# A change to a kernel

A Trainium2 kernel in Tile for eight cores. Each change is traced through the code before it is run; then its result is given, and at the end why.

## The inputs

From the reference program:

~~~python
D_MODEL = 2048
BATCH = 1
SEQ = 512
DEPTH = 1
D_MIX = D_MODEL
GDN_DK = 128
GDN_DV = 128
GDN_HEADS = (D_MIX // 2) // GDN_DV
GDN_CHUNK = 64
CONV_K = 5
HGRN_DK = 128
HGRN_DV = 128
HGRN_HEADS = (D_MIX - GDN_HEADS * GDN_DV) // HGRN_DV
HGRN_CHUNK = 32
D_FF = -(-8 * D_MODEL // (3 * 256)) * 256
NORM_EPS = 1e-6
GA_QK = GDN_HEADS * GDN_DK
GA_V = GDN_HEADS * GDN_DV
GDN_CONV_CH = 2 * GA_QK + GA_V
HB_K = HGRN_HEADS * HGRN_DK
HB_V = HGRN_HEADS * HGRN_DV
SPLIT_SIZES = (GDN_CONV_CH, GA_V, 2 * GDN_HEADS, 2 * GDN_HEADS, HB_K, 2 * HB_K, HB_V, HB_V)
D_IN = GDN_CONV_CH + GA_V + 4 * GDN_HEADS + 3 * HB_K + 2 * HB_V
kernel_name = "hybrid_gdn_hgrn2_parallel_bidir_block"
_drawn_inputs = setup_float32
def setup_float32(seed: int = 0) -> dict:
    key = jax.random.key(0)
    ks = jax.random.split(key, 16)
    f32 = jnp.float32
    nrm = lambda k, shape, fan_in: jax.random.normal(k, shape, f32) * fan_in ** -0.5
    gain = lambda k, shape: 1.0 + 0.02 * jax.random.normal(k, shape, f32)
    dt = jnp.exp(jax.random.uniform(ks[5], (DEPTH, 2, GDN_HEADS), f32,
                                    np.log(1e-3).astype(np.float32), np.log(0.1).astype(np.float32)))
    return {
        "x": jax.random.normal(ks[0], (BATCH, SEQ, D_MODEL), f32),
        "norm1_w": gain(ks[1], (DEPTH, D_MODEL)),
        "w_in": nrm(ks[2], (DEPTH, D_MODEL, D_IN), D_MODEL),
        "conv_w": nrm(ks[3], (DEPTH, CONV_K, GDN_CONV_CH), CONV_K),
        "gdn_a_log": jnp.log(jax.random.uniform(ks[4], (DEPTH, 2, GDN_HEADS), f32, 1.0, 16.0)),
        "gdn_dt_bias": dt + jnp.log(-jnp.expm1(-dt)),
        "gdn_norm_w": gain(ks[6], (DEPTH, GDN_DV)),
        "hgrn_lb_logits": 0.1 * jax.random.normal(ks[7], (DEPTH + 1, 2, HB_K), f32),
        "hgrn_norm_w": gain(ks[8], (DEPTH, HGRN_DV)),
        "w_out": nrm(ks[9], (DEPTH, D_MIX, D_MODEL), D_MIX),
        "norm2_w": gain(ks[10], (DEPTH, D_MODEL)),
        "w_gate": nrm(ks[11], (DEPTH, D_MODEL, D_FF), D_MODEL),
        "w_up": nrm(ks[12], (DEPTH, D_MODEL, D_FF), D_MODEL),
        "w_down": nrm(ks[13], (DEPTH, D_FF, D_MODEL), D_FF),
        "norm_f_w": gain(ks[14], (D_MODEL,)),
    }
def setup_float32(seed=0):
    import zlib
    import numpy as np
    out = dict(_drawn_inputs(seed))
    spreads = {}
    factors = {'norm1_w': 3.558,
     'gdn_norm_w': 6.728,
     'hgrn_lb_logits': 21.883,
     'hgrn_norm_w': 58.236,
     'norm2_w': 11.806,
     'norm_f_w': 7.734}
    for name, (base, spread) in spreads.items():
        noise = np.random.default_rng([zlib.crc32(name.encode()), seed]).standard_normal(out[name].shape)
        drawn = base * np.exp(spread * noise) if base else spread * noise
        out[name] = __import__('jax').numpy.asarray(drawn.astype(out[name].dtype))
    for name, factor in factors.items():
        out[name] = (out[name] * factor).astype(out[name].dtype)
    return out
def setup_inputs():
    return {k: jnp.asarray(v).astype(jnp.bfloat16) for k, v in setup_float32(0).items()}
~~~

## The kernel

This version passes the check below. Parts that the changes do not touch are left out, as marked.

~~~python
import concourse.bass as bass
from concourse import mybir
BF = mybir.dt.bfloat16
F32 = mybir.dt.float32
U8 = mybir.dt.uint8
ALU = mybir.AluOpType
AF = mybir.ActivationFunctionType
AX = mybir.AxisListType
SH = ("core_a", "core_b", "hbm")
RG = [list(range(8))]
EPS = 1e-6
NEG = -1.0e30
def input_shard_spec():
    return {
        "w_out": (None, None, SH),
        "w_gate": (None, None, SH[:2]),
        "w_up": (None, None, SH[:2]),
        "w_down": (None, None, SH),
        "norm2_w": (None, SH),
        "norm_f_w": (SH,),
    }
def allgather(tc, out, in_, stream=None):
    with tc.collective(replica_groups=RG, shared_outs=[out], sems=1, stream=stream) as cc:
        (recv,) = cc.sems
        inc = cc.remote_dma_broadcast_einops(out, in_, remote_sem=recv, repeat="R p f -> S p R f")
        cc.wait_inc(recv, inc, acquire=[out])
def alltoall(tc, out, in_, stream=None):
    with tc.collective(replica_groups=RG, shared_outs=[out], sems=1, stream=stream) as cc:
        (recv,) = cc.sems
        inc = cc.remote_dma_broadcast_einops(out, in_, remote_sem=recv, rearrange="R p S f -> S p R f")
        cc.wait_inc(recv, inc, acquire=[out])
def kernel(tc, ins, outs):
    nc = tc.nc
    V, S, G, T, Q = nc.vector, nc.scalar, nc.gpsimd, nc.tensor, nc.sync
    from contextlib import ExitStack
    with ExitStack() as es:
        cp = es.enter_context(tc.sbuf_pool(name="cp", bufs=1))
        wk = es.enter_context(tc.sbuf_pool(name="wk", bufs=2))
        pp = es.enter_context(tc.psum_pool(name="pp", bufs=1))
        def mm():
            return pp.tile([128, 512], F32, tag="mm", bufs=2, name="mm")
        def after(a, b):
            tc.add_manual_dep(a.ins if hasattr(a, "ins") else a, (b.ins if hasattr(b, "ins") else b).name,
                              mybir.DependencyInfo(mybir.DependencyClass.NoSync, mybir.DependencyReason.DATA), reason="order")
        def qx(dt=F32):
            return pp.tile([128, 512 if dt == F32 else 1024], dt, tag="qx", bufs=1, name="qx")
        def hgp(dt=F32):
            return pp.tile([128, 512 if dt == F32 else 1024], dt, tag="acc", bufs=2, name="hgp")
        def sc(dt=F32):
            return pp.tile([128, 512 if dt == F32 else 1024], dt, tag="sc", bufs=3, name="sc")
        x = ins["x"]
        win = ins["w_in"]
        xs = [cp.tile([128, 2048], BF, name=f"xs{c}", tag=f"xs{c}") for c in range(4)]
        pr1 = cp.tile([16, 128], BF, name="pr1")
        S.dma_start(out=pr1[:], in_=ins["norm1_w"][0, :].rearrange("(k c) -> k c", c=128))
        for c in range(4):
            Q.dma_start(out=xs[c][:], in_=x[0, c * 128:(c + 1) * 128, :])
        spid = Q.partition_id()
        vpid = V.partition_id()
        spar = spid % 2
        vpar = vpid % 2
        tpar = T.partition_id() % 2
        pr2 = cp.tile([32, 128], BF, name="pr2")
        V.memset(pr2[:], 0.0)
        wA = cp.tile([128, 3, 16, 128], BF, name="wA", tag="wA")
        wB = [cp.tile([128, 16, 128], BF, name=f"wB{g}", tag=f"wB{g}") for g in range(5)]
        wZ = cp.tile([128, 16, 128], BF, name="wZ", tag="wZ")
        wba = cp.tile([128, 16, 32], BF, name="wba")
        def load_cols(dst, base, g):
            Q.dma_start(out=dst, in_=win[0, :, bass.ds(spid * 128 + (base + g * 1024), 128)]
                        .rearrange("(k p) c -> p k c", p=128))
        Q.dma_start(out=pr2[0:15, :], in_=ins["conv_w"][0].rearrange("t (g h) -> (t g) h", g=3)[:, bass.ds(spid * 128, 128)])
        for l in range(2):
            Q.dma_start(out=pr2[15 + 2 * l:17 + 2 * l, :], in_=ins["hgrn_lb_logits"][l, :, bass.ds(spid * 128, 128)])
        Q.dma_start(out=pr2[19:20, :], in_=ins["gdn_norm_w"][0:1, :])
        Q.dma_start(out=pr2[20:21, :], in_=ins["hgrn_norm_w"][0:1, :])
        Q.dma_start(out=pr2[21:23, :], in_=ins["norm2_w"][0, :].rearrange("(k c) -> k c", c=128))
        load_cols(wA[:, 1], 0, 1)
        Q.dma_start(out=wba[:], in_=win[0, :, 4096:4128].rearrange("(k p) c -> p k c", p=128))
        adt = cp.tile([128, 2, 2], BF, name="adt")
        Q.dma_start(out=adt[:, 0, :], in_=ins["gdn_a_log"][0, :, bass.ds(spid, 1)].rearrange("d o -> o d").broadcast_to([128, 2]))
        Q.dma_start(out=adt[:, 1, :], in_=ins["gdn_dt_bias"][0, :, bass.ds(spid, 1)].rearrange("d o -> o d").broadcast_to([128, 2]))
        load_cols(wA[:, 2], 0, 2)
        for g in (1, 2, 0):
            load_cols(wB[g][:], 4128, g)
        load_cols(wA[:, 0], 0, 0)
        load_cols(wZ[:], 0, 3)
        for g in (3, 4):
            load_cols(wB[g][:], 4128, g)
        nfw = cp.tile([128, 256], BF, name="nfw")
        Q.dma_start(out=nfw[:], in_=ins["norm_f_w"][:].rearrange("(o c) -> o c", o=1).broadcast_to([128, 256]))
        wo = cp.tile([128, 16, 256], BF, name="wo", tag="wo")
        for h in range(2):
            Q.dma_start(out=wo[:, h * 8:h * 8 + 8, :],
                        in_=ins["w_out"][0, h * 1024:(h + 1) * 1024, :].rearrange("(k p) c -> p k c", p=128))
        xsh = cp.tile([128, 4, 256], BF, name="xsh")
        Q.dma_start(out=xsh[:], in_=x[0, :, bass.ds(spid * 256, 256)].rearrange("(c p) d -> p c d", p=128))
        wg = cp.tile([128, 16, 640], BF, name="wg", tag="wg")
        for h in range(4):
            Q.dma_start(out=wg[:, h * 4:h * 4 + 4, :], in_=ins["w_gate"][0, h * 512:h * 512 + 512, bass.ds(spar * 640, 640)].rearrange("(k p) c -> p k c", p=128))
        wdr = ins["w_down"][0].rearrange("(i q) c -> q i c", q=1408)
        epst = cp.tile([128, 3], F32, name="epst")
        V.memset(epst[:, 0:1], EPS)
        V.memset(epst[:, 1:2], 4 * EPS)
        V.memset(epst[:, 2:3], 128.0 * EPS * EPS)
        dm0 = cp.tile([128, 1], F32, name="dm0")
        S.activation(out=dm0[:], in_=epst[:, 0:1], func=AF.Sqrt)
        phalf = cp.tile([128, 4], F32, name="phalf")
        V.memset(phalf[:], 0.5)
        onesq = cp.tile([128, 128], BF, name="onesq")
        V.memset(onesq[:], 1.0)
        idf = cp.tile([128, 128], F32, name="idf")
        V.memset(idf[:], 1.0)
        G.affine_select(out=idf[:], in_=idf[:], pattern=[[1, 128]], compare_op=ALU.is_equal, fill=0.0, base=0, channel_multiplier=-1)
        idb = cp.tile([128, 128], BF, name="idb")
        G.tensor_copy(idb[:], idf[:])
        onesf = cp.tile([128, 128], F32, name="onesf")
        V.memset(onesf[:], 1.0)
        onesb = cp.tile([128, 1], BF, name="onesb")
        V.memset(onesb[:], 1.0)
        ones128 = cp.tile([128, 1], BF, name="ones128")
        V.memset(ones128[:], 128.0)
        tri = cp.tile([128, 2, 128], F32, name="tri")
        G.affine_select(out=tri[:, 0, :], in_=onesf[:], pattern=[[1, 128]], compare_op=ALU.is_ge, fill=0.0, base=0, channel_multiplier=-1)
        G.affine_select(out=tri[:, 1, :], in_=onesf[:], pattern=[[-1, 128]], compare_op=ALU.is_ge, fill=0.0, base=0, channel_multiplier=1)
        trb = cp.tile([128, 2, 128], BF, name="trb")
        G.tensor_copy(trb[:], tri[:])
        nmask = cp.tile([128, 2, 128], F32, name="nmask")
        G.tensor_scalar(out=nmask[:], in0=tri[:], scalar1=-NEG, scalar2=NEG, op0=ALU.mult, op1=ALU.add)
        levu = cp.tile([128, 7, 128], U8, name="levu")
        blk = cp.tile([128, 7, 128], BF, name="blk")
# ... lines 132 to 137 left out
        G.tensor_tensor(out=levu[:, 0, :], in0=blk[:, 0, :], in1=idb[:], op=ALU.subtract)
        G.tensor_tensor(out=levu[:, 1:7, :], in0=blk[:, 1:7, :], in1=blk[:, 0:6, :], op=ALU.subtract)
        def rsa(out, in_, scale, e=0):
            S.activation(out=out, in_=in_, func=AF.Sqrt, scale=scale, bias=epst[:, e:e + 1])
            V.reciprocal(out=out, in_=out)
        wz = cp.tile([128, 512], BF, name="wz", tag="Lt")
        V.memset(wz[:], 0.0)
        wps_ = mm()
        def warm(n, order=None):
            for i in range(n):
                m_ = T.matmul(wps_[:, 0:448], wz[:, 0:128], wz[:, 0:448], start=True, stop=True)
                if i == 0 and order is not None:
                    after(m_, order)
# ... lines 151 to 153 left out
        hTs = cp.tile([128, 16, 512], BF, name="hTs", tag="hT")
        def hT(k):
            return hTs[:, k, :]
        ssp = cp.tile([128, 4, 2], F32, name="ssp")
        rst = cp.tile([128, 4], F32, name="rst")
        tps = [hgp(BF), hgp(BF), sc(BF), sc(BF), sc(BF),
               pp.tile([128, 1024], BF, tag="mm", bufs=2, name="mmb"), qx(BF)]
        def tr(kk, c, order=None):
            for k2 in range(2):
                m_ = T.transpose(tps[kk][:, k2 * 512 + c * 128:k2 * 512 + (c + 1) * 128], xs[c][:, (kk * 2 + k2) * 128:(kk * 2 + k2 + 1) * 128], idb[:])
                if order is not None:
                    after(m_, order)
            return m_
        evs = []
        def ev(kk):
            for k2 in range(2):
                k = kk * 2 + k2
                src = tps[kk][:, k2 * 512:(k2 + 1) * 512]
                if k % 8 in (1, 4, 7):
                    evs.append(S.activation(out=hT(k), in_=src, func=AF.Copy, scale=n1[:, k:k + 1]))
                    if len(evs) > 1:
                        after(evs[-1], evs[-2])
                else:
                    V.tensor_scalar(out=hT(k), in0=src, scalar1=n1[:, k:k + 1], scalar2=None, op0=ALU.mult)
        junk = cp.tile([128, 2, 2048], BF, name="junk", tag="ag2")
        n1 = cp.tile([128, 16], F32, name="n1")
        pT = cp.tile([128, 32], F32, name="pT")
        chain = {}
        def seq(e, ins_):
            if e in chain:
                after(ins_, chain[e])
            chain[e] = ins_
            return ins_
        def sqr(c):
            n_ = 1088 if c == 3 else 1280
            seq("A", S.activation(out=junk[:, c % 2, 0:n_], in_=xs[c][:, 0:n_], func=AF.Square, accum_out=ssp[:, c, 0:1]))
        def stt(c):
            n_ = 1088 if c == 3 else 1280
            junk2 = wk.tile([128, 1024], BF, name="junk2", tag="f2", bufs=2)
            seq("V", V.scalar_tensor_tensor(out=junk2[:, 0:2048 - n_], in0=xs[c][:, n_:2048], scalar=1.0, in1=xs[c][:, n_:2048], op0=ALU.mult, op1=ALU.mult, accum_out=ssp[:, c, 1:2]))
        def add(c):
            seq("V", V.tensor_tensor(out=rst[:, c:c + 1], in0=ssp[:, c, 0:1], in1=ssp[:, c, 1:2], op=ALU.add))
            seq("A", S.activation(out=rst[:, c:c + 1], in_=rst[:, c:c + 1], func=AF.Sqrt, scale=1.0 / 2048, bias=epst[:, 0:1]))
        def rcp(c):
            seq("V", V.reciprocal(out=rst[:, c:c + 1], in_=rst[:, c:c + 1]))
        def scl(c, n=1):
            for h in range(n):
                xv = xs[c][:, h * 2048 // n:(h + 1) * 2048 // n]
                seq("V", V.tensor_scalar(out=xv, in0=xv, scalar1=rst[:, c:c + 1], scalar2=None, op0=ALU.mult))
            for kk in range(7):
                seq("T", tr(kk, c, chain.get("T")))
            warm((3, 4, 0, 0)[c], chain["T"])
        sqr(0); stt(0); add(0); sqr(1); stt(1); rcp(0); scl(0); add(1)
        sqr(2); stt(2); rcp(1); scl(1); add(2)
        sqr(3); stt(3); rcp(2); add(3); scl(2)
        seq("A", S.copy(out=n1[:], in_=p1[:, 0:16]))
        seq("T", T.transpose(p1[:, 64:96], pr2[:], idb[0:32, 0:32]))
# ... lines 211 to 213 left out
        dg = cp.tile([128, 10, 128], BF, name="dg", tag="wd1")
        pTh = cp.tile([128, 15], F32, name="pTh")
        G.tensor_scalar(out=pTh[:], in0=pT[:, 0:15], scalar1=0.5, scalar2=None, op0=ALU.mult)
# ... lines 217 to 221 left out
        for kk in range(8):
            ev(kk)
            if kk == 3:
                tps.append(hgp(BF))
                for c in range(4):
                    tr(7, c, m_)
# ... lines 228 to 231 left out
        def proj(w):
            ps = mm()
            for k in range(16):
                T.matmul(ps[:], w(k), hT(k), start=(k == 0), stop=(k == 15))
            return ps
        def split(x, shape, name):
            h = cp.tile([128, 2] + shape, BF, name=name)
            V.tensor_copy(h[:, 0], x)
            V.tensor_tensor(out=h[:, 1], in0=x, in1=h[:, 0], op=ALU.subtract)
            return h
        def rowbcast(ps, col, rhs):
            for j in range(2):
                T.matmul(ps, col(j).broadcast_to([128, 128]), rhs, start=(j == 0), stop=(j == 1))
        hw = pT[:, 19:21]
        n2 = pT[:, 21:23]
        qkvp = cp.tile([128, 3, 516], BF, name="qkvp", tag="qkvp")
        V.memset(qkvp[:, :, 0:2], 0.0)
        V.memset(qkvp[:, :, 514:516], 0.0)
        qs = cp.tile([128, 3, 512], BF, name="qs")
        def conv(g, ps, al):
# ... lines 252 to 260 left out
            else:
                cps = cp.tile([128, 512], F32, name=f"cv{g}", tag="xs2")
                V.tensor_scalar(out=cps[:], in0=qkvp[:, g, 0:512], scalar1=pTh[:, g:g + 1], scalar2=None, op0=ALU.mult)
                for t in range(1, 5):
                    pr_ = wk.tile([128, 512], F32, name="pr_", tag="f2", bufs=2)
                    V.tensor_scalar(out=pr_[:], in0=qkvp[:, g, t:t + 512], scalar1=pTh[:, t * 3 + g:t * 3 + g + 1], scalar2=None, op0=ALU.mult)
                    G.tensor_tensor(out=cps[:], in0=cps[:], in1=pr_[:], op=ALU.add)
            return cps
        def silu(g, cps, order=None):
            sg = wk.tile([128, 512], F32, name="sg", tag="f2", bufs=2)
            t_ = S.activation(out=sg[:], in_=cps[:], func=AF.Tanh)
            if order is not None:
                after(t_, order)
            V.scalar_tensor_tensor(out=qs[:, g, :], in0=sg[:], scalar=1.0, in1=cps[:], op0=ALU.add, op1=ALU.mult)
        def sumsq(g, al):
            sq = wk.tile([128, 512], BF, name="sq", tag="b1", bufs=2)
            V.tensor_tensor(out=sq[:], in0=qs[:, g, :], in1=qs[:, g, :], op=ALU.mult)
            sp = al()
            for c in range(4):
                T.matmul(sp[:, c:c + 1], sq[:, c * 128:(c + 1) * 128], onesb[:], start=True, stop=True)
            return sp
        bar = cp.tile([128, 4, 4], F32, name="bar")
        V.tensor_copy(bar[:], bap[:, 0:128].rearrange("p (c t h) -> p t h c", c=4, h=8)[:, :, bass.ds(vpid, 1), :].rearrange("p t o c -> p t (o c)"))
        beta = cp.tile([128, 2, 4], F32, name="beta")
        S.activation(out=beta[:], in_=bar[:, 0:2, :], func=AF.Tanh, scale=0.5)
        V.tensor_scalar(out=beta[:], in0=beta[:], scalar1=0.5, scalar2=0.5, op0=ALU.mult, op1=ALU.add)
        dtb = cp.tile([128, 2], F32, name="dtb")
        V.tensor_copy(dtb[:], adt[:, 1, :])
        ar = cp.tile([128, 2, 4], F32, name="ar")
        V.tensor_tensor(out=ar[:], in0=bar[:, 2:4, :], in1=dtb[:].unsqueeze(2).broadcast_to([128, 2, 4]), op=ALU.add)
        ab = cp.tile([128, 2, 4], F32, name="ab")
        V.scalar_tensor_tensor(out=ab[:], in0=ar[:], scalar=-1.0, in1=ar[:], op0=ALU.mult, op1=ALU.max)
        nea = cp.tile([128, 2], F32, name="nea")
        after(S.activation(out=nea[:], in_=adt[:, 0, :], func=AF.Exp), evs[-1])
        V.tensor_scalar(out=nea[:], in0=nea[:], scalar1=-1.0, scalar2=None, op0=ALU.mult)
        S.activation(out=ab[:], in_=ab[:], func=AF.Exp, scale=-1.0)
        S.activation(out=ab[:], in_=ab[:], func=AF.Ln, bias=1.0)
        gg = cp.tile([128, 2, 4], F32, name="gg")
        V.scalar_tensor_tensor(out=gg[:], in0=ar[:], scalar=0.0, in1=ab[:], op0=ALU.max, op1=ALU.add)
        V.tensor_tensor(out=gg[:], in0=gg[:], in1=nea[:].unsqueeze(2).broadcast_to([128, 2, 4]), op=ALU.mult)
        Gcp = sc()
        for d in range(2):
            T.matmul(Gcp[:, d * 4:d * 4 + 4], tri[:, d, :], gg[:, d, :], start=True, stop=True)
        Gc = cp.tile([128, 2, 4], F32, name="Gc")
# ... lines 305 to 307 left out
        ke = cp.tile([128, 4], F32, name="ke")
        V.tensor_scalar(out=ke[:], in0=ssk[:, 0:4], scalar1=EPS, scalar2=None, op0=ALU.add)
        rk2 = cp.tile([128, 4], F32, name="rk2")
        V.reciprocal(out=rk2[:], in_=ke[:])
        s1 = cp.tile([128, 2, 4], F32, name="s1")
        V.tensor_tensor(out=s1[:], in0=beta[:], in1=rk2[:].unsqueeze(1).broadcast_to([128, 2, 4]), op=ALU.mult)
        ns1 = cp.tile([128, 2, 4], F32, name="ns1")
        V.tensor_scalar(out=ns1[:], in0=s1[:], scalar1=-1.0, scalar2=None, op0=ALU.mult)
        rki = cp.tile([128, 4], F32, name="rki")
        G.tensor_tensor(out=rki[:], in0=ke[:], in1=phalf[:], op=ALU.pow)
        DT = cp.tile([128, 2, 4, 128], F32, name="DT", tag="xs1")
        gbe = cp.tile([128, 2, 512], BF, name="gbe", tag="xs0")
        GT = cp.tile([128, 2, 4], F32, name="GT")
        gb = []
        ggh = split(gg[:], [2, 4], "ggh")
        for d in range(2):
            gb.append(sc())
            for c in range(4):
                rowbcast(gb[d][:, c * 128:(c + 1) * 128], lambda j: ggh[:, j, d, c:c + 1], trb[:, d, :])
# ... lines 327 to 329 left out
        gam = cp.tile([128, 2, 4], F32, name="gam")
        egt = cp.tile([128, 2, 4], F32, name="egt")
        gl = cp.tile([128, 2, 4], F32, name="gl")
        for d in range(2):
            V.tensor_copy(GT[:, d, :], gb[d][:].rearrange("p (c r) -> p c r", c=4)[:, :, 127 if d == 0 else 0])
            S.activation(out=gbe[:, d, :], in_=gb[d][:], func=AF.Exp)
        S.activation(out=gam[:], in_=Gc[:], func=AF.Exp)
        V.tensor_tensor(out=egt[:], in0=GT[:], in1=Gc[:], op=ALU.subtract)
        S.activation(out=egt[:], in_=egt[:], func=AF.Exp)
        S.activation(out=gl[:], in_=GT[:], func=AF.Exp)
# ... lines 340 to 343 left out
        nLt = cp.tile([128, 2, 4, 128], BF, name="nLt", tag="Lt")
        Y = cp.tile([128, 2, 4, 128], BF, name="Y")
        X = cp.tile([128, 2, 4, 128], BF, name="X", tag="X")
# ... lines 347 to 357 left out
        ttb = cp.tile([128, 3, 4, 128], BF, name="ttb")
        G.memset(ttb[:], 0.0)
        for i in range(1, 7):
# ... lines 361 to 363 left out
            for d in range(2):
                tps_ = sc()
                tl.append(tps_)
                hx = slice(0, m) if d == 0 else slice(m, 2 * m)
                for c in range(4):
                    T.matmul(tps_[:, c * 64:(c + 1) * 64].rearrange("p (b e) -> p b e", b=nb), nLt[:, d, c, :], X[:, d, c, :].rearrange("p (b e) -> p b e", b=nb)[:, :, hx], start=True, stop=True)
            for d in range(2):
                tps_ = tl[d]
                tt = ttb[:, (2 * i + d) % 3]
                h = slice(0, m) if d == 0 else slice(m, 2 * m)
                h2 = slice(m, 2 * m) if d == 0 else slice(0, m)
                ttv = tt.rearrange("p c (b e) -> p c b e", b=nb)[:, :, :, h]
                tts.append(S.copy(out=ttv, in_=tps_[:, 0:256].rearrange("p (c b e) -> p c b e", c=4, b=nb)))
                ups = sc()
                uv = ups[:].rearrange("p (w c b e) -> p w c b e", w=2, c=4, b=nb)
# ... lines 379 to 384 left out
                def mk(hh):
                    return levu[:, i, :].rearrange("p (b e) -> p b e", b=nb)[:, :, hh].unsqueeze(1).broadcast_to([128, 4, nb, m])
# ... lines 387 to 390 left out
        lbp = cp.tile([128, 2], F32, name="lbp")
        V.tensor_tensor(out=lbp[:], in0=pT[:, 15:17], in1=pT[:, 17:19], op=ALU.subtract)
        after(S.activation(out=lbp[:], in_=lbp[:], func=AF.Tanh, scale=0.5), evs[-1])
        fc = cp.tile([128, 2], F32, name="fc")
        V.tensor_scalar(out=fc[:], in0=lbp[:], scalar1=-0.25, scalar2=0.25, op0=ALU.mult, op1=ALU.add)
        fa = cp.tile([128, 2], F32, name="fa")
        V.tensor_scalar(out=fa[:], in0=lbp[:], scalar1=0.25, scalar2=0.75, op0=ALU.mult, op1=ALU.add)
        nfc = cp.tile([128, 2], F32, name="nfc")
        V.tensor_scalar(out=nfc[:], in0=fc[:], scalar1=-1.0, scalar2=None, op0=ALU.mult)
        ft = cp.tile([128, 2, 512], F32, name="ft", tag="xs3")
        W = cp.tile([128, 4, 512], BF, name="W", tag="W")
        for d in range(2):
            fr = proj(lambda k, d=d: wB[1 + d][:, k, :])
            th = wk.tile([128, 512], F32, name="th", tag="f1", bufs=4)
            S.activation(out=th[:], in_=fr[:], func=AF.Tanh, scale=0.5)
            V.tensor_scalar(out=ft[:, d, :], in0=th[:], scalar1=fc[:, d:d + 1], scalar2=fa[:, d:d + 1], op0=ALU.mult, op1=ALU.add)
            S.activation(out=W[:, 3 * d, :], in_=th[:], func=AF.Identity, scale=nfc[:, d:d + 1], bias=fc[:, d:d + 1])
        qr = proj(lambda k: wB[0][:, k, :])
        th = wk.tile([128, 512], F32, name="th", tag="f1", bufs=4)
        S.activation(out=th[:], in_=qr[:], func=AF.Tanh, scale=0.5)
        qh = cp.tile([128, 512], BF, name="qh")
        V.scalar_tensor_tensor(out=qh[:], in0=th[:], scalar=1.0, in1=qr[:], op0=ALU.add, op1=ALU.mult)
        kfb = cp.tile([128, 512], BF, name="kfb")
        G.tensor_tensor(out=kfb[:], in0=W[:, 0, :], in1=W[:, 3, :], op=ALU.add)
        V.tensor_tensor(out=W[:, 2, :], in0=qh[:], in1=ft[:, 0, :], op=ALU.mult)
        G.tensor_tensor(out=W[:, 1, :], in0=qh[:], in1=ft[:, 1, :], op=ALU.mult)
        tot = [ft]
        for i in range(7):
            n = 512 >> (i + 1)
            t = cp.tile([128, 2, n], F32, name=f"tot{i}", tag=f"tot{i}")
            pv = tot[-1][:].rearrange("p d (b e) -> p d b e", e=2)
            G.tensor_tensor(out=t[:], in0=pv[:, :, :, 0], in1=pv[:, :, :, 1], op=ALU.mult)
            tot.append(t)
        silu(2, cv2, tts[7])
        kvt_ps = qx(BF)
# ... lines 426 to 429 left out
        vt = cp.tile([128, 4, 128], BF, name="vt")
        for c in range(4):
            S.activation(out=vt[:, c, :], in_=kvt_ps[:, 512 + c * 128:512 + (c + 1) * 128], func=AF.Copy, scale=rki[:, c:c + 1])
        gk = cp.tile([128, 2, 4, 128], BF, name="gk", tag="gk")
        kt = cp.tile([128, 4, 128], BF, name="kt", tag="kh1")
        sge = cp.tile([128, 2, 4], F32, name="sge")
        V.tensor_tensor(out=sge[:], in0=s1[:], in1=egt[:], op=ALU.mult)
# ... lines 437 to 439 left out
        S.copy(out=kt[:], in_=ktp)
        nWT = cp.tile([128, 2, 4, 128], BF, name="nWT", tag="nWT")
        for d in range(2):
            wp = sc()
            for c in range(4):
                T.matmul(wp[:, c * 128:(c + 1) * 128], gk[:, d, c, :], Y[:, d, c, :], start=True, stop=True)
            S.activation(out=nWT[:, d], in_=wp[:].rearrange("p (c r) -> p c r", c=4), func=AF.Copy, scale=-1.0)
        Wv = cp.tile([128, 2, 4, 128], BF, name="Wv")
        Sb = cp.tile([128, 2, 4, 128], BF, name="Sb")
        for step in range(4):
            for d in range(2):
                c = step if d == 0 else 3 - step
                cn = c + 1 if d == 0 else c - 1
                wps = sc()
                T.matmul(wps[:, 0:128], Y[:, d, c, :], vt[:, c, :], start=True, stop=(step == 0))
                if step > 0:
                    T.matmul(wps[:, 0:128], nWT[:, d, c, :], Sb[:, d, c, :], start=False, stop=True)
                if step < 3:
                    wvd = wk.tile([128, 128], BF, name="wvd", tag="wvd", bufs=3)
                    S.activation(out=wvd[:], in_=wps[:, 0:128], func=AF.Copy, scale=sge[:, d, c:c + 1])
                S.activation(out=Wv[:, d, c, :], in_=wps[:, 0:128], func=AF.Copy, scale=s1[:, d, c:c + 1])
                if step < 3:
                    T.matmul(wps[:, 128:256], kt[:, c, :], wvd[:], start=True, stop=True)
                    if step == 0:
                        V.tensor_copy(Sb[:, d, cn, :], wps[:, 128:256])
                    else:
                        V.scalar_tensor_tensor(out=Sb[:, d, cn, :], in0=Sb[:, d, c, :], scalar=gl[:, d, c:c + 1], in1=wps[:, 128:256], op0=ALU.mult, op1=ALU.add)
        AT = cp.tile([128, 4, 128], BF, name="AT")
        lp = hgp()
# ... lines 469 to 471 left out
        V.tensor_tensor(out=AT[:], in0=lp[:].rearrange("p (c r) -> p c r", c=4), in1=idf[:].unsqueeze(1).broadcast_to([128, 4, 128]), op=ALU.mult)
        for i in range(7):
# ... lines 474 to 478 left out
                def half(a, h):
                    return a.rearrange("p (b h e) -> p b h e", h=2, e=m)[:, :, h, :]
# ... lines 481 to 488 left out
            if i < 6:
                V.tensor_tensor(out=Wv4[:, 2:4, :, 1, :], in0=Wv4[:, 2:4, :, 1, :], in1=tv[:, :, :, 0].unsqueeze(3).broadcast_to([128, 2, n2m, m]), op=ALU.mult)
            for t in range(2) if i < 6 else ():
                (V if t or i in (4, 5) else G).tensor_tensor(out=Wv4[:, t, :, 0, :], in0=Wv4[:, t, :, 0, :], in1=tv[:, t, :, 1].unsqueeze(2).broadcast_to([128, n2m, m]), op=ALU.mult)
            lv = lp[:].rearrange("p (c r) -> p c r", c=4)
            if i < 5:
                V.copy_predicated(out=AT[:], mask=levu[:, i, :].unsqueeze(1).broadcast_to([128, 4, 128]), data=lv)
            else:
                for b in range(0, 128, m):
                    o = b ^ m
# ... lines 499 to 503 left out
        sqq = cp.tile([128, 512], BF, name="sqq")
        S.activation(out=sqq[:], in_=qs[:, 0, :], func=AF.Square, scale=128.0 * EPS ** 0.5)
        qkp = qx()
        for c in range(4):
            cs = slice(c * 128, (c + 1) * 128)
            T.matmul(qkp[:, cs], qs[:, 1, cs], qs[:, 0, cs], start=True, stop=True)
        AqT = cp.tile([128, 2, 4, 128], BF, name="AqT")
        qd = cp.tile([128, 2, 4, 128], BF, name="qd", tag="qd")
# ... lines 512 to 515 left out
        for c in range(4):
            ops = []
            for d in range(2):
                ops.append((Wv[:, d, c, :], AqT[:, d, c, :]))
                if not ((d == 0 and c == 0) or (d == 1 and c == 3)):
                    ops.append((Sb[:, d, c, :], qd[:, d, c, :]))
            for n, (l, r) in enumerate(ops):
                T.matmul(oA[:, c * 128:(c + 1) * 128], l, r, start=(n == 0), stop=(n == len(ops) - 1))
        hpri.__exit__(None, None, None)
        zr = proj(lambda k: wZ[:, k, :])
        th = wk.tile([128, 512], F32, name="th", tag="f1", bufs=4)
        S.activation(out=th[:], in_=zr[:], func=AF.Tanh, scale=0.5)
        tl_ = S.activation(out=th[:], in_=th[:], func=AF.Copy, scale=0.5, bias=0.5)
        after(S.preload_act_table_set("natural_log_exp_and_others"), tl_)
        zs = cp.tile([128, 512], BF, name="zs")
        zc = wk.tile([128, 512], F32, name="zc", tag="f1", bufs=4)
        S.copy(out=zc[:], in_=zr[:])
        G.tensor_tensor(out=zs[:], in0=th[:], in1=zc[:], op=ALU.mult)
        yg0 = cp.tile([128, 8, 512], BF, name="yg0", tag="ag1")
        yg1 = cp.tile([128, 2, 8, 256], BF, name="yg1", tag="wd1")
        yy = cp.tile([128, 2, 512], BF, name="yy")
        sq = wk.tile([128, 512], BF, name="sqo", tag="b1", bufs=2)
        S.activation(out=sq[:], in_=oA[:], func=AF.Square)
        oz = wk.tile([128, 512], F32, name="oz", tag="f1", bufs=4)
        oc = wk.tile([128, 512], F32, name="oc", tag="f2", bufs=2)
        S.copy(out=oc[:], in_=oA[:])
        G.tensor_tensor(out=oz[:], in0=oc[:], in1=zs[:], op=ALU.mult)
# ... lines 543 to 545 left out
        lnv = wk.tile([128, 512], F32, name="lnv", tag="f1", bufs=4)
        rnv = wk.tile([128, 512], F32, name="rnv", tag="f1", bufs=4)
        S.activation(out=lnv[:], in_=sp[:], func=AF.Ln, scale=1.0 / 128, bias=epst[:, 2:3])
        S.activation(out=rnv[:], in_=lnv[:], func=AF.Exp, scale=-0.5)
        V.scalar_tensor_tensor(out=yy[:, 0, :], in0=oz[:], scalar=hw[:, 0:1], in1=rnv[:], op0=ALU.mult, op1=ALU.mult)
        allgather(tc, yg0[:], yy[:, 0, :])
# ... lines 552 to 555 left out
        vh = cp.tile([128, 4, 128], BF, name="vh")
        S.copy(out=vh[:], in_=ip[:].rearrange("p (c r) -> p c r", c=4))
        wu = [None] * 5
        def load_wu(f):
            Q.dma_start(out=wu[f][:], in_=ins["w_up"][0, :, bass.ds(spar * 640 + f * 128, 128)].rearrange("(k p) c -> p k c", p=128))
        for f, g in enumerate((1, 2, 0, 4, 3)):
            wu[f] = cp.tile([128, 16, 128], BF, name=f"wu{f}", tag=f"wB{g}")
            if f < 3:
                load_wu(f)
        wgS = cp.tile([128, 16, 128], BF, name="wgS", tag="wZ")
        Q.dma_start(out=wgS[:], in_=ins["w_gate"][0, :, 1280:1408].rearrange("(k p) c -> p k c", p=128))
        wuS = cp.tile([128, 16, 128], BF, name="wuS", tag="xs2")
        Q.dma_start(out=wuS[:], in_=ins["w_up"][0, :, 1280:1408].rearrange("(k p) c -> p k c", p=128))
        wd = [cp.tile([128, 3, 2, 4, 256], BF, name="wd0", tag="wA")]
        kd_ps = [hgp(BF), sc(BF)]
        khs = [cp.tile([128, 3, 128], BF, name="kh0", tag="Lt"), cp.tile([128, 3, 128], BF, name="kh1", tag="kh1")]
        hps = [hgp(), hgp()]
        Hb = [cp.tile([128, 3, 128], BF, name="Hb0", tag="Hb0"), cp.tile([128, 3, 128], BF, name="Hb1", tag="Hb1")]
# ... lines 574 to 576 left out
        WS = cp.tile([128, 2, 3, 128], BF, name="WS", tag="xs0")
        tt_ = tot[7]
        for d, w0 in ((0, 256), (1, 0)):
            src = W[:, 2 - d, w0:w0 + 256].rearrange("p (a b) -> p a b", a=2)
            e_ = V if d else G
            e_.tensor_tensor(out=WS[:, d, 0:2], in0=src, in1=tt_[:, d, 1:3].unsqueeze(2).broadcast_to([128, 2, 128]), op=ALU.mult)
            e_.tensor_scalar(out=WS[:, d, 2], in0=WS[:, d, 1 - d], scalar1=tt_[:, d, 1 + d:2 + d], scalar2=None, op0=ALU.mult)
        S.copy(out=khs[0][:], in_=kd_ps[0][:, 0:384].rearrange("p (c r) -> p c r", c=3))
        V.tensor_copy(out=khs[1][:], in_=kd_ps[1][:, 0:384].rearrange("p (c r) -> p c r", c=3))
# ... lines 586 to 588 left out
        S.copy(out=Hb[0][:], in_=hps[0][:, 0:384].rearrange("p (c r) -> p c r", c=3))
        V.tensor_copy(out=Hb[1][:], in_=hps[1][:, 0:384].rearrange("p (c r) -> p c r", c=3))
        oB = [hgp(), hgp()]
        F, B_ = Hb
# ... lines 593 to 602 left out
        ge = wk.tile([128, 512], F32, name="ge", tag="f1", bufs=4)
        gs = cp.tile([128, 512], F32, name="gs")
        def sig(hs, order=None):
            V.tensor_scalar(out=ge[:, hs], in0=gr[:, hs], scalar1=-80.0, scalar2=None, op0=ALU.max)
            e_ = S.activation(out=ge[:, hs], in_=ge[:, hs], func=AF.Exp, scale=-1.0)
            if order is not None:
                after(e_, order)
            S.activation(out=ge[:, hs], in_=ge[:, hs], func=AF.Ln, bias=1.0)
            S.activation(out=gs[:, hs], in_=ge[:, hs], func=AF.Exp, scale=-1.0)
        sig(slice(0, 256))
        sq = wk.tile([128, 512], BF, name="sqo", tag="b1", bufs=2)
        oz = wk.tile([128, 512], F32, name="oz", tag="f1", bufs=4)
        sp = sc()
        lnv = wk.tile([128, 512], F32, name="lnv", tag="f1", bufs=4)
        rnv = wk.tile([128, 512], F32, name="rnv", tag="f1", bufs=4)
        hss = [slice(0, 256), slice(256, 512)]
        for hf, hs in enumerate(hss):
            S.activation(out=sq[:, hs], in_=oB[hf][:, 0:256], func=AF.Square)
            T.matmul(sp[:, hs], onesq[:], sq[:, hs], start=True, stop=True)
        with tc.collective(replica_groups=RG, shared_outs=[yg1[:]], sems=2) as cc:
            incs = []
            for hf, hs in enumerate(hss):
                if hf:
                    sig(hs, last_)
                V.tensor_tensor(out=oz[:, hs], in0=gs[:, hs], in1=oB[hf][:, 0:256], op=ALU.mult)
                S.activation(out=lnv[:, hs], in_=sp[:, hs], func=AF.Ln, scale=1.0 / 128, bias=epst[:, 1:2])
                last_ = S.activation(out=rnv[:, hs], in_=lnv[:, hs], func=AF.Exp, scale=-0.5)
                V.scalar_tensor_tensor(out=yy[:, 1, hs], in0=oz[:, hs], scalar=hw[:, 1:2], in1=rnv[:, hs], op0=ALU.mult, op1=ALU.mult)
                incs.append(cc.remote_dma_broadcast_einops(yg1[:, hf], yy[:, 1, hs], remote_sem=cc.sems[hf], repeat="R p f -> S p R f"))
            for hf in range(2):
                cc.wait_inc(cc.sems[hf], incs[hf], acquire=[yg1[:, hf]])
        h2s = cp.tile([128, 2, 2, 256], BF, name="h2s", tag="gk")
        x1b = cp.tile([128, 2, 512], BF, name="x1b", tag="nWT")
        ssq = sc()
        sqs = cp.tile([128, 2, 512], BF, name="sqs", tag="X")
        hg = cp.tile([128, 2, 2, 8, 256], BF, name="hg", tag="hT")
        ssg = cp.tile([128, 8, 4], F32, name="ssg")
        sst = cp.tile([128, 4], F32, name="sst")
# ... lines 641 to 649 left out
        def gate0(hf):
            for dt in range(2):
                for ps, w_ in ((g0, wg[:, :, 0:128]), (u0, wu[0][:])):
                    for r in range(8):
                        k = 2 * r + dt
                        m_ = T.matmul(ps[:, hf * 256:(hf + 1) * 256], w_[:, k, :], hg[:, hf, dt, r, :], start=(hf == 0 and k == 0), stop=(hf == 1 and k == 15), skip_group_check=True)
            return m_
        with tc.collective(replica_groups=RG, shared_outs=[hg[:], ssg[:]], sems=5, stream="x1") as cc:
            incs = []
            for hf in range(2):
                hs = slice(hf * 256, (hf + 1) * 256)
                for dt in range(2):
                    ds_ = slice(dt * 128, (dt + 1) * 128)
                    for k in range(8):
                        T.matmul(wps[dt][:, hs], wo[:, 8 + k, ds_], yg1[:, hf, k, :], start=False, stop=(hf == 1 and k == 7), skip_group_check=True)
                    if dt:
                        S.activation(out=h2s[:, hf, dt, :], in_=wps[dt][:, hs], func=AF.Copy, scale=n2[:, dt:dt + 1])
                    else:
                        V.tensor_scalar(out=h2s[:, hf, dt, :], in0=wps[dt][:, hs], scalar1=n2[:, dt:dt + 1], scalar2=None, op0=ALU.mult)
                    incs.append(cc.remote_dma_broadcast_einops(hg[:, hf, dt], h2s[:, hf, dt, :], remote_sem=cc.sems[hf * 2 + dt], repeat="R p f -> S p R f"))
            for dt in range(2):
                S.activation(out=sqs[:, dt, :], in_=wps[dt][:], func=AF.Square)
                V.tensor_copy(x1b[:, dt, :], wps[dt][:])
            for j in range(2):
                cc.wait_inc(cc.sems[j], incs[j], acquire=[hg[:, 0, j]])
            lastg = gate0(0)
            for c in range(4):
                for dt in range(2):
                    m_ = T.matmul(ssq[:, c:c + 1], sqs[:, dt, c * 128:(c + 1) * 128], onesb[:], start=(dt == 0), stop=(dt == 1))
                    if c == 0 and dt == 0:
                        after(m_, lastg)
            V.tensor_copy(sst[:], ssq[:, 0:4])
            inc = cc.remote_dma_broadcast_einops(ssg[:], sst[:], remote_sem=cc.sems[4], repeat="R p f -> S p R f")
            for j in range(2):
                cc.wait_inc(cc.sems[2 + j], incs[2 + j], acquire=[hg[:, 1, j]])
            cc.wait_inc(cc.sems[4], inc, acquire=[ssg[:]])
        gate0(1)
        r2 = cp.tile([128, 4], F32, name="r2")
        V.tensor_reduce(out=r2[:], in_=ssg[:].rearrange("p r c -> p c r"), axis=AX.X, op=ALU.add)
        S.activation(out=r2[:], in_=r2[:], func=AF.Ln, scale=1.0 / 2048, bias=epst[:, 0:1])
        S.activation(out=r2[:], in_=r2[:], func=AF.Exp, scale=-0.5)
        r2h = split(r2[:], [4], "r2h")
        r2p = hgp()
        for c in range(4):
            rowbcast(r2p[:, c * 128:(c + 1) * 128], lambda j: r2h[:, j, c:c + 1], idb[:])
        r2b = cp.tile([128, 512], F32, name="r2b")
        V.tensor_copy(r2b[:], r2p[:])
        wd.append(cp.tile([128, 5, 4, 256], BF, name="wd1", tag="wd1"))
        def load_wd0():
            V.tensor_copy(wd[0][0:1, :, :, 0, 0], hg[0:1, 1, 1, 0:6, 0].rearrange("p (a b) -> p a b", a=3))
            for f in range(3):
                for h in range(2):
                    Q.dma_start(out=wd[0][:, f, h], in_=wdr[h * 640 + f * 128:h * 640 + f * 128 + 128, :, :])
            for f in (3, 4):
                V.tensor_copy(wu[f][0:1, 0, 0:1], hg[0:1, 1, 1, 0:1, 0])
                load_wu(f)
        def load_wd1():
            V.tensor_copy(wd[1][0:1, :, 0, 0], ag[0][0:1, 0:5, 0])
            for f in range(5):
                r0 = f % 2 * 640 + (3 + f // 2) * 128 if f < 4 else 1280
                Q.dma_start(out=wd[1][:, f], in_=wdr[r0:r0 + 128, :, :])
        load_wd0()
        x1t = cp.tile([128, 4, 256], F32, name="x1t", tag="xs1")
        for h in range(2):
            xp = hgp(BF)
            for c2 in range(2):
                c = h * 2 + c2
                for dt in range(2):
                    T.transpose(xp[:, c2 * 256 + dt * 128:c2 * 256 + (dt + 1) * 128], x1b[:, dt, c * 128:(c + 1) * 128], idb[:])
            V.tensor_copy(x1t[:, 2 * h:2 * h + 2, :], xp[:, 0:512].rearrange("p (a b) -> p a b", a=2))
        act = cp.tile([128, 2, 512], BF, name="act")
        ag = [cp.tile([128, 8, 512], BF, name="ag0", tag="wo"), cp.tile([128, 8, 512], BF, name="ag1", tag="ag1"), cp.tile([128, 8, 512], BF, name="ag2", tag="ag2")]
        acc = [pp.tile([128, 2, 256], F32, tag="acc", bufs=2, name=f"acc{h}") for h in range(2)]
        ag5 = ag[2][:].rearrange("p r f -> p (r f)")[:, 0:2048].rearrange("p (r f) -> p r f", r=8)
        def gate_up(f):
            gp = sc() if f else g0
            if f < 5:
                up = mm() if f else u0
                if f:
                    for ps, w_ in ((gp, wg[:, :, f * 128:(f + 1) * 128]), (up, wu[f][:])):
                        for k in range(16):
                            T.matmul(ps[:].rearrange("p (a b) -> p a b", a=2), w_[:, k, :], hg[:, :, k % 2, k // 2, :], start=(k == 0), stop=(k == 15))
                n, g_, u, rb_ = 512, gp[:], up[:], r2b[:]
            else:
                for g, w_ in enumerate((wgS, wuS)):
                    for k in range(16):
                        T.matmul(gp[:, g * 256:(g + 1) * 256], w_[:, k, :], hg[:, bass.ds(tpar, 1), k % 2, k // 2, :], start=(g == 0 and k == 0), stop=(k == 15), skip_group_check=True)
                n, g_, u, rb_ = 256, gp[:, 0:256], gp[:, 256:512], r2b[:, bass.ds(vpar * 256, 256)]
            gsx = wk.tile([128, 512], F32, name="gsx", tag="f1", bufs=4)
            V.tensor_tensor(out=gsx[:, 0:n], in0=g_, in1=rb_, op=ALU.mult)
            sl = wk.tile([128, 512], F32, name="sl", tag="f2", bufs=2)
            S.activation(out=sl[:, 0:n], in_=gsx[:, 0:n], func=AF.Silu)
            V.tensor_tensor(out=act[:, f % 2, 0:n], in0=sl[:, 0:n], in1=u, op=ALU.mult)
            if f == 5:
                dm = wk.tile([64, 1], F32, name="dm", tag="r3")
                S.activation(out=dm[:], in_=sl[0:64, 0:1], func=AF.Sqrt, scale=0.0)
            allgather(tc, ag[f % 3][:] if f < 5 else ag5, act[:, f % 2, 0:n])
        def down(f, c):
            out = acc[c % 2][:, c // 2, :]
            if f < 5:
                for r in range(8):
                    w_ = wd[0][:, f, r % 2, r // 2, :] if f < 3 else wd[1][:, (f - 3) * 2 + r % 2, r // 2, :]
                    T.matmul(out, ag[f % 3][:, r, c * 128:(c + 1) * 128], w_, start=(f == 0 and r == 0 and c < 2), stop=False, skip_group_check=True)
            else:
                for i in range(4):
                    T.matmul(out, ag5[:, 2 * i + c // 2, c % 2 * 128:c % 2 * 128 + 128], wd[1][:, 4, i, :], start=False, stop=(i == 3), skip_group_check=True)
        for f in range(6):
            gate_up(f)
            if f == 1:
                load_wd1()
            if 0 < f < 4:
                for c in range(4):
                    down(f - 1, c)
        fgb = cp.tile([128, 4, 8, 260], BF, name="fgb", tag="wA")
        otb = cp.tile([128, 4, 8, 256], BF, name="otb", tag="wg")
        def last(c):
            down(5, c)
            x2 = wk.tile([128, 256], F32, name="x2", tag="f1", bufs=4)
            V.scalar_tensor_tensor(out=x2[:], in0=acc[c % 2][:, c // 2, :], scalar=r2[:, c:c + 1], in1=x1t[:, c, :], op0=ALU.mult, op1=ALU.add)
            pay = wk.tile([128, 260], BF, name="pay", tag="pay", bufs=4)
            sp3 = pay[:, 256:260].bitcast(F32)
            V.memset(sp3[:, 1:2], 0.0)
            sj = wk.tile([128, 256], BF, name="sj", tag="b1", bufs=2)
            S.activation(out=sj[:], in_=x2[:], func=AF.Square, accum_out=sp3[:, 0:1])
            V.tensor_tensor(out=pay[:, 0:256], in0=x2[:], in1=nfw[:], op=ALU.mult)
            return pay
        def fin(c):
            cs = slice(c * 128, (c + 1) * 128)
            fg = fgb[:, c]
            r3 = wk.tile([128, 1], F32, name="r3", tag="r3")
            V.tensor_reduce(out=r3[:], in_=fg[:, :, 256:260].bitcast(F32)[:, :, 0], axis=AX.X, op=ALU.add)
            rsa(r3[:], r3[:], 1.0 / 2048)
            ot = otb[:, c]
            orr = outs[0][0, cs, :].rearrange("p (a b) -> p a b", a=8)
            V.tensor_scalar(out=ot[:, 0:5], in0=fg[:, 0:5, 0:256], scalar1=r3[:, 0:1], scalar2=None, op0=ALU.mult)
            S.activation(out=ot[:, 5:8], in_=fg[:, 5:8, 0:256], func=AF.Copy, scale=r3[:, 0:1])
            Q.dma_start(out=orr, in_=ot)
        with tc.collective(replica_groups=RG, shared_outs=[fgb[:]], sems=4) as cc:
            incs = []
            def send(c):
                pay = last(c)
                incs.append(cc.remote_dma_broadcast_einops(fgb[:, c].bitcast(F32), pay[:].bitcast(F32), remote_sem=cc.sems[c], repeat="R p f -> S p R f"))
            for c in range(2):
                down(3, c)
                down(4, c)
            send(0)
            send(1)
            for c in (2, 3):
                down(3, c)
                down(4, c)
                send(c)
                if c == 2:
                    cc.wait_inc(cc.sems[0], incs[0], acquire=[fgb[:, 0]])
                    fin(0)
            for c in (1, 2, 3):
                cc.wait_inc(cc.sems[c], incs[c], acquire=[fgb[:, c]])
                fin(c)
~~~

## The check

Each version is built for the chip and then run in the instruction-level simulator with its race detector on. The run must end, and the outputs must be finite and agree with the reference within bounds. A version can fail by a data race, a semaphore race, a deadlock, NaN or inf, wrong values, a read of memory that it has not written, or a refusal by the build. The simulator fills memory that was never written with NaN and refuses most reads of bytes that still belong to an earlier tile. Tile gives a tile its slot at its first write; tiles of one tag take their slots in the order in which the code first writes them, while other ready work may be reordered; a deadlock over slots is found when the kernel is built. The race detector takes semaphore waits and drains, with what follows from them, as order. Queue order serves between TensorE's matmuls and transposes, except in the row-tile case below; on another engine it does not order a compute instruction's write after an earlier compute instruction's read, whatever the distance. It also counts as data races, when nothing orders them, two engines on one PSUM bank and 32-partition quadrant, reads included; two matmuls from different row tiles of one tiling mode into one bank and quadrant; and two Pool instructions in which different Q7 cores both read or both write the same 16 partitions, the cores being counted from each operand's start partition. A wait on an engine's compute instruction covers its earlier compute instructions. Most reads of SBUF or PSUM bytes last written under another tensor's name are refused, padding included.

## Change 1, to the kernel above

~~~diff
--- before.py
+++ after.py
@@ -1,5 +1,6 @@
 import concourse.bass as bass
 from concourse import mybir
+from concourse.libnrt import PhysicalAddress, get_dma_mask_from_physical, logical_to_physical_core_id
 BF = mybir.dt.bfloat16
 F32 = mybir.dt.float32
 U8 = mybir.dt.uint8
@@ -761,6 +762,7 @@
                 for c in range(4):
                     down(f - 1, c)
         fgb = cp.tile([128, 4, 8, 260], BF, name="fgb", tag="wA")
+        G.memset(fgb[:], 0.0)
         otb = cp.tile([128, 4, 8, 256], BF, name="otb", tag="wg")
         def last(c):
             down(5, c)
@@ -785,13 +787,16 @@
             S.activation(out=ot[:, 5:8], in_=fg[:, 5:8, 0:256], func=AF.Copy, scale=r3[:, 0:1])
             Q.dma_start(out=orr, in_=ot)
         with tc.collective(replica_groups=RG, shared_outs=[fgb[:]], sems=4) as cc:
-            incs = []
             def send(c):
                 pay = last(c)
-                incs.append(cc.remote_dma_broadcast_einops(fgb[:, c].bitcast(F32), pay[:].bitcast(F32), remote_sem=cc.sems[c], repeat="R p f -> S p R f"))
-            for c in range(2):
-                down(3, c)
-                down(4, c)
+                for arm in tc.SwitchCoreId([mybir.EngineType.Pool], n=512):
+                    rank = arm.logical % 8
+                    phys = [logical_to_physical_core_id(arm.logical - rank + r, arm.node_id_4, trn_type="TRN2") for r in range(8)]
+                    masks = [get_dma_mask_from_physical(p, phys[0]) for p in phys]
+                    to = PhysicalAddress.from_phys(phys[0])
+                    cc.remote_dma(fgb[:, c, rank], pay[:], remote_sem=cc.sems[c], pid=to.pnc, routing_id=to.rid, dma_engine_mask=masks[rank])
+                    if rank == 0:
+                        cc.wait_inc(cc.sems[c], sum(bin(m).count("1") for m in masks), acquire=[fgb[:, c]])
             send(0)
             send(1)
             for c in (2, 3):
@@ -799,8 +804,6 @@
                 down(4, c)
                 send(c)
                 if c == 2:
-                    cc.wait_inc(cc.sems[0], incs[0], acquire=[fgb[:, 0]])
                     fin(0)
             for c in (1, 2, 3):
-                cc.wait_inc(cc.sems[c], incs[c], acquire=[fgb[:, c]])
                 fin(c)
~~~

### Trace

1. The diff, hunk by hunk.
   - The import adds three address helpers. No buffer is touched.
   - `G.memset(fgb[:], 0.0)` adds a Pool write over `fgb`, tag "wA", `[128, 4, 8, 260]` BF.
   - In the last collective, `incs = []` and the broadcast of `pay` go. A `tc.SwitchCoreId` over Pool takes their place, with `cc.remote_dma` of `pay[:]` into `fgb[:, c, rank]` at `phys[0]`, and a `cc.wait_inc` in the rank 0 arm only.
   - The loop `for c in range(2): down(3, c); down(4, c)` is deleted, in front of `send(0)` and `send(1)`.
   - The two later `cc.wait_inc` lines in front of `fin` are deleted.

2. The memset's slot. Could `fgb` now take "wA" while `wd[0]` is still read? `wd[0]` is read by `down(f, c)` for f < 3. The main loop issues `down(0..2)` at f = 1, 2, 3, all before the memset in the code. The tag's writers in code order are `wA`, `wd0`, `fgb`, and the memset is now the first write of `fgb`. Tile holds it until the last matmul on `wd[0]` has released the slot. The later `down(3..5)` calls read `wd[1]`, tag "wd1". No cycle arises.

3. The memset's operands and space. `fgb` is 4*8*260*2 = 16640 bytes per partition, as before, in SBUF. BF is an ordinary memset dtype, and Pool may write SBUF. A tag is sized by its largest tile, so the pool does not grow.

4. Memset against incoming writes. Could a peer's payload land in core 0's `fgb` before core 0 clears it? `fgb[:]` is listed in `shared_outs` of a collective entered after the memset, so the memset is a local access recorded before that collective takes the buffer over. Peers may write only after the collective's ready signal, which depends on the buffer's earlier accesses. The order stands on that dependency and not on Pool queue order.

5. The payload shapes. `pay` is `[128, 260]` BF and `fgb[:, c, rank]` is `[128, 260]` BF. The old form viewed both as F32, 130 wide. A plain copy moves the same 520 bytes per partition, so the F32 sum kept in columns 256:260 survives as raw bits. All of `pay` is written before the send: columns 0:256 by the multiply, and both F32 words of the tail by the memset and `accum_out`.

6. The semaphore counts. On rank 0, `cc.sems[c]` is to receive increments from eight senders, each sending with `masks[rank]`. The wait asks for the summed number of set bits over all eight masks. Each chunk c has its own semaphore, so chunk 1 arrivals cannot satisfy chunk 0's wait. The Trainium skill's DMA page warns that two DMAs in flight sharing one semaphore can meet an intermediate wait early. Here the wait is for the full total of all eight, so nothing smaller can pass it. How this call counts increments per mask bit is not printed, and the Trainium skill does not say; that remains a risk rather than a finding.

7. Could the wait hang? Core 0's Pool blocks inside `send(0)` until eight payloads arrive. Senders need their own `last(0)` and the collective's ready signals, which precede the wait. `last(1)` on core 0 uses TensorE, VectorE and ScalarE, not Pool. Ranks 1 to 7 have no `cc.wait_inc` in their arms, and no payload's increment is aimed at them. Nothing waits in a circle.

8. The deleted waits. For rank 0 the acquire now sits in the arm, ahead of every `fin(c)` in code order, so `fin` reads `fgb[:, c]` after it. On ranks 1 to 7 the bytes come from the local memset, so the read is of written zeros. There `r3` sums to 0, `rsa` gives 1/sqrt(EPS) = 1000, and 0*1000 = 0 is finite. Those cores write zeros to their whole output. Whether only core 0's output is compared is not shown, so this point alone does not decide.

9. The deleted `down` loop. Where else do chunks 3 and 4 of the feed-forward reach `acc` for c = 0 and c = 1? The main loop runs `gate_up(f)` for f = 0..5 and calls `down(f - 1, c)` only under `0 < f < 4`, so it gives `down(0..2)` for all four c. The second place was the deleted loop, for c = 0, 1. The third is `for c in (2, 3): down(3, c); down(4, c); send(c)`, which is kept. `last(c)` adds only `down(5, c)`.

10. The sums by hand.
    - c = 0, bank `acc[0]`, columns 0:256: contributions f = 0, 1, 2, 5.
    - c = 1, bank `acc[1]`, columns 0:256: f = 0, 1, 2, 5.
    - c = 2, bank `acc[0]`, columns 256:512: f = 0, 1, 2, 3, 4, 5.
    - c = 3: all six as well.
    
    Each f < 5 gathers 8 cores of 128 hidden columns, 1024 in all, and f = 5 gives 512, which together make 5632 = D_FF. So the first 256 tokens lose 2048 of 5632 hidden columns.

11. Does that raise an error before it shows as a value? The start flag is set at f = 0, r = 0, c < 2, and those matmuls remain, so the bank holds written sums. `ag[0]` and `ag[1]`, refilled by f = 3 and f = 4, are still read for c = 2, 3. `acc[0][:, 0, :]` is read by VectorE in `last(0)` before the later matmuls on c = 2 in the same bank; Tile serializes that pair, as it did before. The partial sum is finite.

12. Size of the error. `norm2_w` is scaled by 11.806, which enters both gate and up, so the feed-forward term is large beside `x1t`. Dropping over a third of it changes `x2` for rows 0 to 255 in magnitude and direction. The final norm rescales each row and cannot restore the direction. Core 0 itself, with every payload correctly received, outputs these rows wrong.

13. Weighing. The missing `down(3, c)` and `down(4, c)` for c = 0, 1 are certain on every schedule and hit every core. Zero outputs on ranks 1 to 7 come second, and count only if those cores are compared. The new calls' unprinted behaviour (switch arms, masks) leaves a smaller chance of a refusal or race first. The forecast is a run that ends with finite outputs that disagree with the reference in the first 256 tokens.

Verdict before the run: it gives wrong values (chance of passing: 4 in 100).

### Result

The version produced NaN or inf.

~~~text
concourse.bass_interp.WorkerFailure: Worker process crashed during simulation: 3 (exit code 1), 4 (exit code 1), 5 (exit code 1), 7 (exit code 1), 8 (exit code 1)
Worker 3 raised bass_rust.NonfiniteError: pay_2518 has 1 nan elements, 0.0030048076923076925%
(The other workers' errors are in this exception's `raised`, and on stderr.)
~~~

## Trying a fix

Worker 3 reports 1 nan element in `pay_2518`, 0.0030048% of it: one of 128 * 260 = 33280, so `pay` was counted as BF elements. Columns 256:260 hold two F32 words, the `accum_out` sum and a zero. The sum's low half is arbitrary mantissa bits; read as BF, about one in 256 has an all-ones exponent, and 128 partitions carry one each. Both old operands were viewed as F32; the new `cc.remote_dma` line passes `pay[:]` and `fgb[:, c, rank]` as BF. Step 5 followed the bytes, not this reading. The repair is to restore both F32 views at the send; rounding the sum to BF instead would lose its precision. The deleted `down(3, c)`, `down(4, c)` loop, found in step 9, would then give wrong rows 0 to 255, so it returns too.

~~~diff
--- before.py
+++ after.py
@@ -795,7 +795,10 @@
                     masks = [get_dma_mask_from_physical(p, phys[0]) for p in phys]
                     to = PhysicalAddress.from_phys(phys[0])
-                    cc.remote_dma(fgb[:, c, rank], pay[:], remote_sem=cc.sems[c], pid=to.pnc, routing_id=to.rid, dma_engine_mask=masks[rank])
+                    cc.remote_dma(fgb[:, c, rank].bitcast(F32), pay[:].bitcast(F32), remote_sem=cc.sems[c], pid=to.pnc, routing_id=to.rid, dma_engine_mask=masks[rank])
                     if rank == 0:
                         cc.wait_inc(cc.sems[c], sum(bin(m).count("1") for m in masks), acquire=[fgb[:, c]])
+            for c in range(2):
+                down(3, c)
+                down(4, c)
             send(0)
             send(1)
~~~

Viewed as F32, each word of `pay` is a finite sum, a zero, or a pair of BF values whose upper one is finite, so no NaN is read. The restored loop gives chunks 0 and 1 all six contributions, with no new tile or space. What the first fault may have hidden is the count per mask bit on core 0, and the zero outputs of ranks 1 to 7, which fail if those cores are compared. These two keep the forecast only moderately favourable. Chance of passing: 66 in 100.

The patched version was refused by the build.

~~~text
(TensorTensor: I-203)Source Kernel "test_kernel:timed_kernel"File "kernel.py",line 139 [ERROR] [NCC_EBIR028] Integer TensorTensor operation subtract requires matching dtypes for all operands, got in0=bfloat16 in1=bfloat16 out=uint8 - All operands of an integer TensorTensor operation on Pool must have the same dtype. Shift operations are the exception where in1 (shift amount) must be uint32.
~~~

### A second try, on top of the first

The message no longer names `pay` or a nan, but gives no values, so it confirms the first cause only in part. Another refusal shows: line 139, in0=bfloat16, in1=bfloat16, out=uint8, subtract on Pool. With the import added, line 139 is `G.tensor_tensor(out=levu[:, 0, :], ...)`, which takes `idb` from `blk`, both BF, into the U8 `levu`. Neither change 1 nor the first patch edits it, and the printed text does not show why the unchanged kernel got past this rule. The next line writes `levu[:, 1:7, :]` from two BF slices of `blk` in the same way. A repair needs a U8 result without a mixed-dtype Pool subtract. A BF scratch tile and a copy would take space; issuing both subtracts on VectorE takes none, and the rule quoted is for Pool.

~~~diff
--- before.py
+++ after.py
@@ -137,6 +137,6 @@
             G.affine_select(out=vw, in_=vw, pattern=[[-m, 128 // m], [0, m]], compare_op=ALU.is_ge, fill=0.0, base=0, channel_multiplier=1)
             G.affine_select(out=vw, in_=vw, pattern=[[m, 128 // m], [0, m]], compare_op=ALU.is_ge, fill=0.0, base=m - 1, channel_multiplier=-1)
-        G.tensor_tensor(out=levu[:, 0, :], in0=blk[:, 0, :], in1=idb[:], op=ALU.subtract)
-        G.tensor_tensor(out=levu[:, 1:7, :], in0=blk[:, 1:7, :], in1=blk[:, 0:6, :], op=ALU.subtract)
+        V.tensor_tensor(out=levu[:, 0, :], in0=blk[:, 0, :], in1=idb[:], op=ALU.subtract)
+        V.tensor_tensor(out=levu[:, 1:7, :], in0=blk[:, 1:7, :], in1=blk[:, 0:6, :], op=ALU.subtract)
         def rsa(out, in_, scale, e=0):
             S.activation(out=out, in_=in_, func=AF.Sqrt, scale=scale, bias=epst[:, e:e + 1])
~~~

VectorE computes in fp32 and converts on output, so differences of small whole numbers such as 0 and 1 arrive in `levu` exactly. Tile orders the two writes after the writes of `blk` and `idb` and before the mask reads, and no space is added. The risks are a further build refusal, perhaps in the new remote sends or switch arms, and a comparison that covers ranks 1 to 7. The untouched origin of this message keeps the chance moderate. Chance of passing: 55 in 100.

The patched version passed the check.

The run confirms that the F32 views, the restored loop and the two VectorE subtracts together pass (not run on a chip); none was tested alone. By the check's order a version is built before it is run, so the build's refusal had confirmed nothing about the NaN, not even in part; only this last run did. The views quiet a check on bytes that were already right, while the loop restores lost sums and the subtracts lift the build's refusal. The core 0 gather is kept, and only Pool's part in `levu` is given up. "small whole numbers such as 0 and 1" guesses at left-out lines that fill `blk`.

## Why change 1 failed

The simulator tests a copied value in the operand's dtype. This follows from the share counted over BF elements, and from the kernel above, whose send moved words packed in the same way as F32 and passed. That view protected them: it tests each fp32 word whole, where a BF view tests each half as a value of its own.

On a chip a BF to BF copy without a cast moves these bits unchanged (the Trainium skill's DMA page ties casting to differing dtypes), so there only the dropped `down` calls would give wrong values on core 0 (not run).

The second fault's rule is the build's own: an integer subtract on Pool takes one dtype for all operands. VectorE was accepted for the same dtypes. What let these lines through before the change is not shown.

The trace in hindsight. Step 5 went wrong. It saw the old F32 view disappear and concluded that the sum "survives as raw bits". That holds for the bytes, but leaves out that the simulator tests what a BF operand reads. Step 13 then ranked a comparison at the end above a check met during the sends.

Step 7 is false in saying that Pool blocks inside `send(0)`: `cc.wait_inc` executes nothing by default, and later accesses of `fgb[:, c]` wait. Step 8 needs the join as well: accesses after the switch wait for the largest count over the arms.

The missing `down(3, c)` and `down(4, c)` for c = 0, 1 are real by steps 9 and 10 (2048 of 5632 columns), but the first run stopped before any comparison. The patched version restores them and passes with core 0 still the only receiver, so the zeros that step 8 expects on ranks 1 to 7 do not fail this check.

To carry over. When a change drops a `bitcast` from a copy of a buffer that packs fp32 words into bf16 columns, read the copy's operand in its new dtype: the low half of a finite fp32 word can be a bf16 NaN that the simulator rejects, though the bytes are right.
